# A change to a kernel

A Trainium2 kernel in Tile for eight cores. Each change is traced through the code before it is run; then its result is given, and at the end why.

## The inputs

From the reference program:

~~~python
D_MODEL = 1024
BATCH = 1
SEQ = 256
DEPTH = 1
N_MIXERS = 2
ATT_HEADS = 8
ATT_HEAD_DIM = D_MODEL // ATT_HEADS
MOBA_BLOCK = 256
MOBA_TOPK = 3
MOBA_QUERY_CHUNK = 32
MLSTM_HEADS = 8
MLSTM_DV = D_MODEL // MLSTM_HEADS
MLSTM_DQK = MLSTM_DV // 2
MLSTM_CHUNK = 64
GATE_SOFTCAP = 15.0
D_FF = 4 * D_MODEL
RMS_EPS = 1e-6
N_ATTN_LAYERS = (DEPTH + N_MIXERS - 1) // N_MIXERS
N_MLSTM_LAYERS = DEPTH // N_MIXERS
kernel_name = "hybrid_moba_mlstm_sandwich_block"
_drawn_inputs = setup_float32
def setup_float32(seed: int = 0) -> dict:
    key = jax.random.key(0)
    ks = jax.random.split(key, 16)
    f32 = jnp.float32
    def dense(k, shape):
        return jax.random.normal(k, shape, f32) * shape[-2] ** -0.5
    def gain(k, shape):
        return 1.0 + 0.05 * jax.random.normal(k, shape, f32)
    H = MLSTM_HEADS
    mlstm_in = 2 * H * MLSTM_DQK + 2 * H * MLSTM_DV + 2 * H
    i_bias = 0.1 * jax.random.normal(ks[13], (N_MLSTM_LAYERS, H), f32)
    f_bias = 3.0 + 0.5 * jax.random.normal(ks[14], (N_MLSTM_LAYERS, H), f32)
    return {
        "x": jax.random.normal(ks[0], (BATCH, SEQ, D_MODEL), f32),
        "norm_mix_pre": gain(ks[1], (DEPTH, D_MODEL)),
        "norm_mix_post": gain(ks[2], (DEPTH, D_MODEL)),
        "norm_ffn_pre": gain(ks[3], (DEPTH, D_MODEL)),
        "norm_ffn_post": gain(ks[4], (DEPTH, D_MODEL)),
        "w_up": dense(ks[5], (DEPTH, D_MODEL, D_FF)),
        "w_down": dense(ks[6], (DEPTH, D_FF, D_MODEL)),
        "attn_w_qkv": dense(ks[7], (N_ATTN_LAYERS, D_MODEL, 3 * ATT_HEADS * ATT_HEAD_DIM)),
        "attn_w_o": dense(ks[8], (N_ATTN_LAYERS, ATT_HEADS * ATT_HEAD_DIM, D_MODEL)),
        "mlstm_w_in": dense(ks[9], (N_MLSTM_LAYERS, D_MODEL, mlstm_in)),
        "mlstm_b_gates": jnp.concatenate([i_bias, f_bias], axis=-1),
        "mlstm_norm_h": gain(ks[10], (N_MLSTM_LAYERS, H * MLSTM_DV)),
        "mlstm_w_out": dense(ks[11], (N_MLSTM_LAYERS, H * MLSTM_DV, D_MODEL)),
    }
def setup_float32(seed=0):
    import zlib
    import numpy as np
    out = dict(_drawn_inputs(seed))
    spreads = {}
    factors = {}
    for name, (base, spread) in spreads.items():
        noise = np.random.default_rng([zlib.crc32(name.encode()), seed]).standard_normal(out[name].shape)
        drawn = base * np.exp(spread * noise) if base else spread * noise
        out[name] = __import__('jax').numpy.asarray(drawn.astype(out[name].dtype))
    for name, factor in factors.items():
        out[name] = (out[name] * factor).astype(out[name].dtype)
    return out
def setup_inputs():
    return {k: jnp.asarray(v).astype(jnp.bfloat16) for k, v in setup_float32(0).items()}
~~~

## The kernel

This version passes the check below.

~~~python
import ml_dtypes
import numpy as np
from concourse import bass, mybir
from concourse.kernels.custom_comms.operand import DstId, remote_transfer
from concourse.libnrt import PhysicalAddress
from concourse.replica_groups import get_dma_mask_from_physical, logical_to_physical_core_id
BF16 = mybir.dt.bfloat16
F32 = mybir.dt.float32
I32 = mybir.dt.int32
ALU = mybir.AluOpType
ACT = mybir.ActivationFunctionType
AX = mybir.AxisListType
ENG = mybir.EngineType
EPS = 1e-6
NEG = -1e30
GROUPS = [list(range(8))]
OUT = 10
def input_shard_spec():
    every = ("core_a", "core_b", "hbm")
    return {
        "w_up": (None, None, every),
        "w_down": (None, every, None),
        "attn_w_o": (None, every, None),
    }
def share(mask, c, n):
    engines = [e for e in range(16) if mask >> e & 1]
    return sum(1 << e for e in engines[c::n])
def kernel(tc, ins, outs):
    nc = tc.nc
    x, out = ins["x"][0], outs[0][0]
    wqkv, wo = ins["attn_w_qkv"][0], ins["attn_w_o"][0]
    wup, wdown = ins["w_up"][0], ins["w_down"][0]
    slopes = nc.inline_tensor(
        np.exp2(-np.arange(1, 9)).astype(ml_dtypes.bfloat16).reshape(8, 1), name="slopes"
    )
    with (
        tc.sbuf_pool(name="sb", bufs=1) as sb,
        tc.psum_pool(name="psa", bufs=4) as psa,
        tc.psum_pool(name="psb", bufs=3) as psb,
        tc.psum_pool(name="psw", bufs=1) as psw,
    ):
        u_all = [[sb.tile([128, 512], BF16, name=f"u_all{t}{d}") for d in range(2)] for t in range(2)]
        hT_all = [[sb.tile([128, 8, 16 * n], BF16, name=f"hT_all{t}{n}") for n in (2, 6)] for t in range(2)]
        y_all = [[sb.tile([128, n], BF16, name=f"y_all{t}{i}") for i, n in enumerate(ns)]
                 for t, ns in enumerate(((512, 512), (512, 256, 128, 128)))]
        out_all = [sb.tile([128, n, 512], BF16, name=f"out_all{i}") for i, n in enumerate((2, 1, 1))]
        warm = sb.tile([128, 512], BF16, name="warm")
        nc.vector.memset(warm[:], 0.0)
        with (
            tc.collective(
                replica_groups=GROUPS,
                sems=OUT + 3,
                shared_outs=[t[:] for t in (*u_all[0], *u_all[1], *hT_all[0], *hT_all[1], *y_all[0], *y_all[1], *out_all)],
            ) as cc,
            tc.manual_schedule(engines={ENG.PE, ENG.Activation, ENG.DVE, ENG.SP}),
        ):
            x_sb = [sb.tile([128, 2, 512], BF16, name=f"x_sb{i}") for i in range(2)]
            xr = x.rearrange("(tt p) d -> p tt d", p=128)
            wq_sb = [sb.tile([128, 8, 128], BF16, name=f"wq{j}") for j in range(3)]
            wq_r = wqkv.rearrange("(h p k) (j c) -> p h k j c", h=2, k=4, j=3)
            g1 = sb.tile([128, 2, 4], BF16, name="g1")
            sl = sb.tile([128, 1], BF16, name="sl")
            nc.vector.memset(sl[:], 0.0)
            xo = [sb.tile([128, 128], BF16, name=f"xo{t}") for t in range(2)]
            wo_sb = sb.tile([128, 1024], BF16, name="wo_sb")
            wup_sb = [sb.tile([128, n, 512], BF16, name=f"wup{n}") for n in (6, 2)]
            wdn_sb = [sb.tile([128, 4, n], BF16, name=f"wdn{i}") for i, n in enumerate((256, 256, 512))]
            gains = [sb.tile([128, 128], BF16, name=n) for n in ("gpost", "gfpre")]
            gpost, gfpre = gains
            nc.sync.dma_start(out=x_sb[0][:], in_=xr[:, :, :512])
            nc.scalar.dma_start(out=g1[:], in_=ins["norm_mix_pre"][0].rearrange("(h p k) -> p h k", h=2, k=4))
            nc.scalar.dma_start(out=x_sb[1][:], in_=xr[:, :, 512:])
            nc.scalar.preload_act_table_set("natural_log_exp_and_others")
            pid = nc.sync.partition_id()
            for j in range(3):
                for hf in range(2):
                    ks = slice(4 * hf, 4 * hf + 4)
                    nc.sync.dma_start(out=wq_sb[j][:, ks], in_=wq_r[:, hf, :, j, bass.ds(pid * 128, 128)])
                    if (j, hf) == (1, 0):
                        nc.sync.dma_start(out=sl[0:1, :], in_=slopes[bass.ds(pid, 1), :])
            nc.sync.dma_start(out=wo_sb[:], in_=wo)
            wup_r = wup.rearrange("(k q) f -> q k f", q=128)
            for k in range(0, 4, 2):
                nc.sync.dma_start(out=wup_sb[0][:, k:k + 2], in_=wup_r[:, k:k + 2])
            xo_r = x.rearrange("(u t) (e j) -> u e t j", u=2, e=8)
            for tt in range(2):
                nc.sync.dma_start(out=xo[tt][:], in_=xo_r[tt, :, bass.ds(pid * 16, 16), :])
            def load_gain(dst, name):
                nc.sync.dma_start(
                    out=dst[:],
                    in_=ins[name][0:1, :].rearrange("o (e j) -> e o j", e=8).broadcast_to([8, 16, 128]))
            load_gain(gpost, "norm_mix_post")
            load_gain(gfpre, "norm_ffn_pre")
            wdn_r = wdown.rearrange("(p c) d -> p c d", c=4)
            wps = psw.tile([128, 512], F32, name="wps")
            def fill(n, cols=256):
                for _ in range(n):
                    nc.tensor.matmul(wps[:, :cols], warm[:, :128], warm[:, :cols], start=True, stop=True)
            dif = sb.tile([128, 128], F32, name="dif")
            nc.gpsimd.iota(dif[:], pattern=[[1, 128]], base=0, channel_multiplier=-1,
                           allow_small_or_imprecise_dtypes=True)
            ident = sb.tile([128, 128], BF16, name="ident")
            nc.vector.tensor_single_scalar(ident[:], dif[:], 0.0, ALU.is_equal)
            identf = sb.tile([128, 128], F32, name="identf")
            nc.vector.tensor_single_scalar(identf[:], dif[:], 0.0, ALU.is_equal)
            ones = sb.tile([128, 128], BF16, name="ones")
            nc.vector.memset(ones[:], 1.0)
            epsb = sb.tile([128, 1], F32, name="epsb")
            nc.vector.memset(epsb[:], EPS)
            dsc = sb.tile([128, 2, 256], F32, name="dsc")
            dist = sb.tile([128, 2, 256], BF16, name="dist")
            for tt in range(2):
                n = 128 * (tt + 1)
                nc.gpsimd.iota(dsc[:, tt, :n], pattern=[[1, n]], base=-128 * tt, channel_multiplier=-1,
                               allow_small_or_imprecise_dtypes=True)
                nc.gpsimd.affine_select(out=dist[:, tt, :n], in_=dsc[:, tt, :n], compare_op=ALU.is_ge, fill=NEG,
                                        base=128 * tt, pattern=[[-1, n]], channel_multiplier=1)
            dscT = sb.tile([128, 128], F32, name="dscT")
            distT = sb.tile([128, 2, 128], BF16, name="distT")
            nc.gpsimd.iota(dscT[:], pattern=[[-1, 128]], base=0, channel_multiplier=1,
                           allow_small_or_imprecise_dtypes=True)
            nc.gpsimd.affine_select(out=distT[:, 1], in_=dscT[:], compare_op=ALU.is_ge, fill=NEG,
                                    base=0, pattern=[[1, 128]], channel_multiplier=-1)
            nc.gpsimd.iota(distT[:, 0], pattern=[[-1, 128]], base=-128, channel_multiplier=1,
                           allow_small_or_imprecise_dtypes=True)
            dii = sb.tile([128, 128], I32, name="dii")
            nc.gpsimd.iota(dii[:], pattern=[[1, 128]], base=0, channel_multiplier=-1)
            dii2 = sb.tile([128, 64, 2], I32, name="dii2")
            nc.gpsimd.iota(dii2[:], pattern=[[2, 64], [0, 2]], base=1, channel_multiplier=-1)
            bsum2 = sb.tile([128, 64, 2], F32, name="bsum2")
            dm31 = sb.tile([128, 64, 2], I32, name="dm31")
            bsump = sb.tile([128, 128], BF16, name="bsump")
            sel2 = sb.tile([128, 2, 16, 2], BF16, name="sel2")
            bsum = sb.tile([128, 128], F32, name="bsum")
            bsumb = sb.tile([128, 128], BF16, name="bsumb")
            dm15 = sb.tile([128, 128], I32, name="dm15")
            sel = sb.tile([128, 2, 32], BF16, name="sel")
            epsl = sb.tile([128, 1], F32, name="epsl")
            nc.vector.memset(epsl[:], EPS * 2.0 ** 40)
            dmask = sb.tile([128, 128], F32, name="dmask")
            nc.vector.tensor_scalar(dmask[:], identf[:], 31.5, -32.0, ALU.mult, ALU.add)
            F32R = mybir.dt.float32r
            def token_sum(dst, groups, rows):
                nc.tensor.matmul(dst, groups.bitcast(F32R), rows.bitcast(F32R), start=True, stop=True)
            def rsqrt_mean(dst, src, scratch, bias):
                nc.scalar.activation(scratch, src, ACT.Ln, bias=bias, scale=1.0 / 1024)
                nc.scalar.activation(dst, scratch, ACT.Exp, scale=-0.5)
            fill(5, 512)
            ss = sb.tile([128, 4], F32, name="ss")
            junk = sb.tile([128, 2, 1024], BF16, name="junk")
            g1f = sb.tile([128, 8], F32, name="g1f")
            xTp = [sb.tile([128, 2, 256], BF16, name=f"xT{k}") for k in range(4)]
            xT = [xTp[k // 2][:, k % 2] for k in range(8)]
            xview = [t[:].rearrange("p t (q k) -> p t k q", k=4) for t in x_sb]
            pts = [psa.tile([128, 2, 256], F32, name="pt", tag="a") for _ in range(4)]
            pt7 = psb.tile([128, 256], F32, name="pt7", tag="b")
            def transpose(ks):
                for k in ks:
                    for tt in range(2):
                        dst = pt7[:] if k == 7 else pts[k // 2][:, k % 2]
                        nc.tensor.matmul(dst[:, tt * 128:(tt + 1) * 128], xview[k // 4][:, tt, k % 4], ident[:],
                                         start=True, stop=True)
            def stat_act(tt, hf):
                nc.scalar.activation(junk[:, tt, 512 * hf:512 * hf + 512], x_sb[hf][:, tt],
                                     ACT.Square, scale=1.0 / 32, accum_out=ss[:, 2 * tt:2 * tt + 1])
            def stat_dve(tt, hf):
                nc.vector.tensor_tensor_reduce(
                    junk[:, tt, 512 * hf:512 * hf + 512], x_sb[hf][:, tt],
                    x_sb[hf][:, tt], 1.0, 1024 * EPS, ALU.mult, ALU.add,
                    accum_out=ss[:, 2 * tt + 1:2 * tt + 2])
            def evac_act(k):
                nc.scalar.activation(xT[k], pts[k // 2][:, k % 2], ACT.Copy, scale=g1f[:, k:k + 1])
            def evac_dve(k):
                nc.vector.tensor_tensor(xTp[k // 2][:], pts[k // 2][:],
                                        g1[:, k // 4, k % 4:k % 4 + 2].unsqueeze(2).broadcast_to([128, 2, 256]), ALU.mult)
            transpose(range(4))
            transpose(range(4, 8))
            stat_act(1, 0)
            stat_dve(0, 0)
            nc.gpsimd.tensor_copy(g1f[:], g1[:].rearrange("p h k -> p (h k)"))
            evac_dve(0)
            stat_act(0, 1)
            evac_act(2)
            evac_act(3)
            stat_dve(1, 1)
            evac_dve(4)
            rstd = sb.tile([128, 4], F32, name="rstd")
            sident = sb.tile([128, 128], BF16, name="sident")
            for tt in range(2):
                nc.scalar.activation(rstd[:, 2 + tt:3 + tt], ss[:, 2 * tt + 1:2 * tt + 2], ACT.Ln,
                                     bias=ss[:, 2 * tt:2 * tt + 1], scale=1.0 / 1024)
            rstb = sb.tile([128, 2, 2], BF16, name="rstb")
            nc.scalar.activation(rstd[:, 0:2], rstd[:, 2:4], ACT.Exp, scale=-0.5)
            nc.scalar.activation(rstb[:, 0], rstd[:, 2:4], ACT.Exp, scale=-0.5)
            evac_act(6)
            nc.vector.tensor_scalar(xT[7], pt7[:], g1f[:, 7:8], None, ALU.mult)
            nc.vector.tensor_tensor(rstb[:, 1], rstd[:, 0:2], rstb[:, 0], ALU.subtract)
            nc.vector.tensor_single_scalar(dm15[:], dii[:], 15, ALU.bitwise_and)
            nc.vector.memset(sel[:], 0.0)
            nc.vector.tensor_single_scalar(bsum[:], dm15[:], 0, ALU.is_equal)
            qps = psb.tile([128, 256], F32, name="qps", tag="b")
            kps = [psb.tile([128, 128], F32, name=f"kps{t}", tag="b") for t in range(2)]
            rps = wps[:, :256]
            sc1 = psa.tile([128, 256], F32, name="sc1", tag="a")
            sc0 = psa.tile([128, 128], F32, name="sc0", tag="a")
            st1 = psa.tile([128, 2, 128], F32, name="st1", tag="a")
            st0 = psa.tile([128, 128], F32, name="st0", tag="a")
            def query(ks):
                for k in ks:
                    nc.tensor.matmul(qps[:], wq_sb[0][:, k], xT[k], start=k == 0, stop=k == 6)
            query((0, 1, 2, 3))
            query((4, 5))
            def key(hf, tt):
                for k in range(4 * hf, 4 * hf + 4):
                    nc.tensor.matmul(kps[tt][:], wq_sb[1][:, k], xT[k][:, tt * 128:(tt + 1) * 128],
                                     start=k == 0, stop=k == 7)
            key(0, 0)
            slps = psb.tile([128, 1], F32, name="slps", tag="b")
            nc.tensor.matmul(slps[:], ones[:], sl[:], start=True, stop=True)
            nc.vector.tensor_scalar(sident[:], ident[:], slps[:], None, ALU.mult)
            for tt in range(2):
                for hl in range(2):
                    nc.tensor.matmul(rps[:, tt * 128:(tt + 1) * 128],
                                     rstb[:, hl, tt:tt + 1].broadcast_to([128, 128]),
                                     ident[:], start=hl == 0, stop=hl == 1)
            query((7, 6))
            key(0, 1)
            key(1, 0)
            key(1, 1)
            nc.tensor.matmul(sc0[:], sident[:], dist[:, 0, :128], start=True, stop=False)
            nc.tensor.matmul(st0[:], sident[:], distT[:, 1], start=True, stop=False)
            rB = sb.tile([128, 256], F32, name="rB")
            nc.scalar.copy(rB[:], rps)
            qT = sb.tile([128, 256], BF16, name="qT")
            kT = sb.tile([128, 256], BF16, name="kT")
            v = sb.tile([128, 2, 128], BF16, name="v")
            nc.vector.scalar_tensor_tensor(qT[:], qps[:], 128.0 ** -0.5, rB[:], ALU.mult, ALU.mult)
            for tt in range(2):
                ts = slice(128 * tt, 128 * tt + 128)
                nc.vector.tensor_tensor(kT[:, ts], kps[tt][:], rB[:, ts], ALU.mult)
            vps = [psb.tile([128, 128], F32, name=f"vps{t}", tag="b") for t in range(2)]
            def value(tt, ks):
                for k in ks:
                    nc.tensor.matmul(vps[tt][:], xT[k][:, tt * 128:(tt + 1) * 128], wq_sb[2][:, k],
                                     start=k == 0, stop=k == 7)
            value(0, range(4))
            nc.tensor.matmul(sc0[:], qT[:, :128], kT[:, :128], start=False, stop=True)
            nc.tensor.matmul(st0[:], kT[:, :128], qT[:, :128], start=False, stop=False)
            nc.tensor.matmul(sc1[:], sident[:], dist[:, 1], start=True, stop=False)
            nc.tensor.matmul(st1[:], sident[:], distT[:], start=True, stop=False)
            nc.tensor.matmul(sc1[:], qT[:, 128:], kT[:], start=False, stop=True)
            value(0, range(4, 8))
            pT = wup_sb[1][:].rearrange("p k (a b) -> p (k a) b", b=128)
            nmax = sb.tile([128, 2], BF16, name="nmax")
            for tt, sc in ((0, sc0), (1, sc1)):
                if tt == 1:
                    nc.vector.tensor_copy(bsumb[:], bsum[:])
                    for j in range(2):
                        nc.vector.tensor_single_scalar(
                            sel[:, j, 16 * j:16 * j + 16], dm15[:, 16 * j:16 * j + 16], 0, ALU.is_equal)
                    nc.vector.tensor_scalar(v[:, 0], vps[0][:], rstd[:, 0:1], None, ALU.mult)
                nc.vector.tensor_reduce(nmax[:, tt:tt + 1], sc[:], AX.X, ALU.max, negate=True)
            nm = [nmax[:, tt:tt + 1].broadcast_to([128, 128]) for tt in range(2)]
            nc.tensor.matmul(st0[:], nm[0], ident[:], start=False, stop=True)
            value(1, range(8))
            nc.scalar.activation(pT[:, 0], st0[:], ACT.Exp)
            nc.vector.tensor_scalar(v[:, 1], vps[1][:], rstd[:, 1:2], None, ALU.mult)
            rl = sb.tile([128, 2], F32, name="rl")
            oT = sb.tile([128, 256], BF16, name="oT")
            uo = [[sb.tile([128, 512], BF16, name=f"uo{t}{d}") for d in range(2)] for t in range(2)]
            lps = psb.tile([128, 2], F32, name="lps", tag="b")
            def scale_dve(dst, src, tt):
                nc.vector.tensor_scalar(dst, src, rl[:, tt:tt + 1], None, ALU.mult)
            def scale_act(dst, src, tt):
                nc.scalar.activation(dst, src, ACT.Copy, scale=rl[:, tt:tt + 1])
            def attend(tt):
                ops = psb.tile([128, 128], F32, name=f"ops{tt}", tag="b")
                for sc in range(tt + 1):
                    nc.tensor.matmul(ops[:], v[:, sc], pT[:, tt + sc], start=sc == 0, stop=sc == tt)
                for sc in range(tt + 1):
                    nc.tensor.matmul(lps[:, tt:tt + 1], pT[:, tt + sc], ones[:, 0:1],
                                     start=sc == 0, stop=sc == tt)
                nc.scalar.copy(oT[:, tt * 128:(tt + 1) * 128], ops[:])
                if tt == 0:
                    nc.vector.reciprocal(rl[:, 0:1], lps[:, 0:1])
            def project_out(tt, dd):
                for i, (lo, hi) in enumerate(((0, 288), (288, 512)) if tt == 0 else ((0, 512),)):
                    pool, tag = (psb, "b") if (tt, dd, i) == (0, 1, 1) else (psa, "a")
                    yps = pool.tile([128, hi - lo], F32, name="yps", tag=tag)
                    nc.tensor.matmul(yps[:], oT[:, tt * 128:(tt + 1) * 128], wo_sb[:, dd * 512 + lo:dd * 512 + hi],
                                     start=True, stop=True)
                    scale = (scale_act, scale_dve)[i if tt == 0 else dd]
                    scale(uo[tt][dd][:, lo:hi], yps[:], tt)
                sem = cc.sems[2 if tt else dd]
                inc = cc.remote_dma_broadcast_einops(
                    u_all[tt][dd][:], uo[tt][dd][:], remote_sem=sem,
                    rearrange="R (S p) d -> S (R p) d")
                if tt == 0:
                    cc.wait_inc(sem, inc, acquire=[u_all[0][dd][:]])
                elif dd == 1:
                    cc.wait_inc(sem, 2 * inc, acquire=[t[:] for t in u_all[1]])
            attend(0)
            nc.tensor.matmul(st1[:, 0], kT[:, :128], qT[:, 128:], start=False, stop=False)
            nc.tensor.matmul(st1[:, 1], kT[:, 128:], qT[:, 128:], start=False, stop=False)
            nc.tensor.matmul(st1[:, 0], nm[1], ident[:], start=False, stop=False)
            nc.tensor.matmul(st1[:, 1], nm[1], ident[:], start=False, stop=True)
            nc.scalar.activation(pT[:, 1:3], st1[:], ACT.Exp)
            project_out(0, 0)
            project_out(0, 1)
            attend(1)
            nc.sync.dma_start(out=wup_sb[1][:], in_=wup_r[:, 6:])
            nc.vector.reciprocal(rl[:, 1:2], lps[:, 1:2])
            for dd in range(2):
                project_out(1, dd)
            gpf = sb.tile([128, 128], BF16, name="gpf")
            nc.vector.scalar_tensor_tensor(gpf[:], gpost[:], 2.0 ** 20, gfpre[:], ALU.mult, ALU.mult)
            fill(1)
            nc.scalar.copy(wup_sb[0][0:1, 4, 0:1], uo[1][0][0:1, 0:1])
            nc.sync.dma_start(out=wup_sb[0][:, 4:6], in_=wup_r[:, 4:6])
            tp = [psb.tile([128, 128], F32, name=f"tp{t}", tag="b") for t in range(2)]
            tot = psb.tile([128, 2], F32, name="tot", tag="b")
            st = sb.tile([128, 4], F32, name="st")
            jk = sb.tile([128, 128], BF16, name="jk")
            rr = sb.tile([128, 2, 2], F32, name="rr")
            ups, ug, d1 = {}, {}, {}
            hT = [sb.tile([128, 128], BF16, name=f"hT{t}") for t in range(2)]
            def rank_sum(name, parts):
                total = psa.tile([128, 128], F32, name=name, tag="a")
                for g in range(4):
                    for j in range(2):
                        col = 128 * (2 * (g % 2) + j)
                        nc.tensor.matmul(total[32 * g:32 * g + 32], sel[:, j], parts[g // 2][:, col:col + 128],
                                         start=j == 0, stop=j == 1)
                return total
            def rank_sum2(name, parts):
                total = psa.tile([128, 128], F32, name=name, tag="a")
                for j in range(2):
                    for g in range(4):
                        part, col = parts[j], 128 * g
                        if j == 1 and len(parts) == 4 and g >= 2:
                            part, col = parts[g], 0
                        nc.tensor.matmul(total[32 * g:32 * g + 32], sel2[:, j].rearrange("k p j -> k (p j)"),
                                         part[:, col:col + 128], start=j == 0, stop=j == 1)
                return total
            def project(tt):
                nc.scalar.activation(jk[:], ups[tt][:], ACT.Square, accum_out=st[:, tt:tt + 1])
                ug[tt] = sb.tile([128, 128], BF16, name=f"ug{tt}")
                nc.vector.tensor_tensor(ug[tt][:], ups[tt][:], gpf[:], ALU.mult)
            def rms(tt):
                token_sum(tot[:, tt:tt + 1], bsum[:], st[:, tt:tt + 1])
                nc.scalar.activation(rr[:, tt, 1:2], tot[:, tt:tt + 1], ACT.Ln, bias=epsl[:], scale=2.0 ** 30)
                d1[tt] = sb.tile([128, 128], BF16, name=f"d1{tt}")
                nc.scalar.activation(d1[tt][:], dmask[:], ACT.Exp, scale=rr[:, tt, 1:2])
            def gather(tt):
                nc.tensor.matmul(tp[tt][:], ug[tt][:], d1[tt][:], start=False, stop=True)
                for w in range(2):
                    cols = slice(0, 32) if w == 0 else slice(32, 128)
                    copy = nc.vector.tensor_copy if tt == 0 else nc.scalar.copy
                    copy(hT[tt][:, cols], tp[tt][:, cols])
                    sem = cc.sems[3 + 2 * tt + w]
                    inc = cc.remote_dma_broadcast_einops(
                        hT_all[tt][w][:], hT[tt][:, cols], remote_sem=sem, repeat="R p f -> S p R f")
                    cc.wait_inc(sem, inc, acquire=[hT_all[tt][w][:]])
            h = [sb.tile([128, 128], F32, name=f"h{t}") for t in range(2)]
            e3 = sb.tile([128, 2, 2], F32, name="e3")
            def residual(tt):
                nc.scalar.activation(rr[:, tt, 0:1], rr[:, tt, 1:2], ACT.Exp, scale=-0.5)
                ug2 = sb.tile([128, 128], F32, name=f"ugp{tt}")
                nc.vector.scalar_tensor_tensor(ug2[:], ups[tt][:], 2.0 ** 20, gpost[:], ALU.mult, ALU.mult)
                nc.vector.scalar_tensor_tensor(h[tt][:], ug2[:], rr[:, tt, 0:1], xo[tt][:], ALU.mult, ALU.add)
            ups[0] = rank_sum("ups0", u_all[0])
            project(0)
            xg = [sb.tile([128, 128], BF16, name=f"xg{t}") for t in range(2)]
            for tt in range(2):
                nc.vector.tensor_tensor(xg[tt][:], xo[tt][:], gfpre[:], ALU.mult)
            fill(3)
            rms(0)
            fill(3)
            nc.vector.tensor_copy(wdn_sb[0][0:1, 0, 0:1], d1[0][0:1, 0:1])
            nc.sync.dma_start(out=wdn_sb[0][:], in_=wdn_r[:, :, :256])
            for tt in range(2):
                nc.tensor.matmul(tp[tt][:], xg[tt][:], ident[:], start=True, stop=False)
            gather(0)
            ups[1] = rank_sum("ups1", u_all[1])
            project(1)
            nc.vector.tensor_single_scalar(dm31[:], dii2[:], 31, ALU.bitwise_and)
            nc.vector.tensor_single_scalar(bsum2[:], dm31[:], 2, ALU.is_lt)
            nc.vector.tensor_copy(bsump[:].rearrange("k (g p j) -> k g p j", g=4, j=2),
                                  bsumb[:].rearrange("k (j g p) -> k g p j", g=4, j=2))
            nc.vector.memset(sel2[:], 0.0)
            for j in range(2):
                nc.vector.tensor_copy(sel2[:, j, :, j], sel[:, 0, :16])
            fill(2)
            rms(1)
            residual(0)
            fill(4)
            st2 = sb.tile([128, 2, 2], BF16, name="st2")
            hp = [sb.tile([128, 128], F32, name=f"hp{t}") for t in range(2)]
            gfp = sb.tile([128, 128], BF16, name="gfp")
            def next_half():
                gather(1)
                residual(1)
                nc.scalar.copy(wdn_sb[1][0:1, 0, 0:1], hT[1][0:1, 64:65])
                nc.sync.dma_start(out=wdn_sb[1][:], in_=wdn_r[:, :, 256:512])
                for c in range(0, 512, 256):
                    nc.sync.dma_start(out=wdn_sb[2][:, :, c:c + 256], in_=wdn_r[:, :, 512 + c:768 + c])
                gf_v = ins["norm_ffn_post"][0:1, :].rearrange("o (j g c) -> j g o c", j=2, g=4)
                for j in range(2):
                    nc.sync.dma_start(out=gfp[j::2], in_=gf_v[j].broadcast_to([4, 16, 128]))
                for j in range(2):
                    for tt in range(2):
                        nc.sync.dma_start(out=hp[tt][j::2], in_=h[tt][64 * j:64 * j + 64])
            y = [[sb.tile([128, 512], BF16, name=f"y{t}{d}") for d in range(2)] for t in range(2)]
            wv = [t[:].rearrange("p k (q c) -> p k c q", c=4) for t in wup_sb]
            aT = [sb.tile([128, 4, 128], BF16, name=f"aT{t}") for t in range(2)]
            for tt in range(2):
                aps = [(psb if c < 2 + tt else psa).tile([128, 128], F32, name="aps", tag="b" if c < 2 + tt else "a")
                       for c in range(4)]
                for w in range(2):
                    for c in range(4):
                        if (tt, w, c) == (0, 0, 3):
                            next_half()
                        for e in (range(2), range(2, 8))[w]:
                            i = 16 * (e - 2 * w)
                            nc.tensor.matmul(aps[c][:], wv[e // 6][:, e % 6, c], hT_all[tt][w][:, :, i:i + 16],
                                             start=e == 0, stop=e == 7)
                for c in range(4):
                    r = sb.tile([128, 128], F32, name=f"r{tt}{c}")
                    nc.scalar.activation(r[:], aps[c][:], ACT.Relu)
                    nc.vector.tensor_tensor(aT[tt][:, c], r[:], r[:], ALU.mult)
                if tt == 0:
                    for u in range(2):
                        nc.scalar.activation(jk[:], h[u][:], ACT.Square, accum_out=st[:, 2 + u:3 + u])
                    nc.vector.tensor_copy(st2[:, 0], st[:, 2:4])
                    nc.vector.tensor_tensor(st2[:, 1], st[:, 2:4], st2[:, 0], ALU.subtract)
            toth = psa.tile([128, 2], F32, name="toth", tag="a")
            for hl in range(2):
                nc.tensor.matmul(toth[:], bsump[:], st2[:, hl], start=hl == 0, stop=hl == 1)
            nc.vector.tensor_scalar(e3[:, 0], toth[:], 1.0 / 1024, EPS, ALU.mult, ALU.add)
            nc.vector.scalar_tensor_tensor(e3[:, 1], e3[:, 0], EPS, e3[:, 0], ALU.mult, ALU.mult)
            for tt in range(2):
                for dd in range(2):
                    banks = [(0, 256), (256, 512)]
                    if (tt, dd) == (1, 1):
                        banks = [(0, 256), (256, 384), (384, 512)]
                    for lo, hi in banks:
                        yps = psa.tile([128, hi - lo], F32, name="yps", tag="a")
                        col = dd * 512 + lo
                        wd, col = (wdn_sb[col // 256], col % 256) if col < 512 else (wdn_sb[2], col - 512)
                        for c in range(4):
                            nc.tensor.matmul(yps[:], aT[tt][:, c], wd[:, c, col:col + hi - lo],
                                             start=c == 0, stop=c == 3)
                        if lo == 0 or hi == 384:
                            nc.vector.tensor_copy(y[tt][dd][:, lo:hi], yps[:])
                        else:
                            nc.scalar.copy(y[tt][dd][:, lo:hi], yps[:])
                    pieces = banks if (tt, dd) == (1, 1) else ((0, 512),)
                    for i, (lo, hi) in enumerate(pieces):
                        k = dd + i
                        sem = cc.sems[7 + tt + k // 2]
                        inc = cc.remote_dma_broadcast_einops(
                            y_all[tt][k][:], y[tt][dd][:, lo:hi], remote_sem=sem,
                            rearrange="R (S p) d -> S (R p) d")
                        if k % 2:
                            cc.wait_inc(sem, inc * 2, acquire=[t[:] for t in y_all[tt][k - 1:k + 1]])
            s3 = sb.tile([128, 2, 4], F32, name="s3")
            o = [sb.tile([128, 128], BF16, name=f"o{t}") for t in range(2)]
            zps, zg = {}, {}
            def total(tt):
                if tt == 0:
                    zps[0] = rank_sum2("zps", y_all[0])
                else:
                    zps[1] = rank_sum2("zps", y_all[1])
            def square(tt):
                nc.scalar.activation(jk[:], zps[tt][:], ACT.Square, accum_out=s3[:, tt, 0:1])
                zg[tt] = sb.tile([128, 128], F32, name=f"zg{tt}")
                nc.vector.tensor_tensor(zg[tt][:], zps[tt][:], gfp[:], ALU.mult)
            def mean(tt):
                tot3 = psb.tile([128, 1], F32, name="tot3", tag="b")
                token_sum(tot3[:], bsum2[:].rearrange("k a b -> k (a b)"), s3[:, tt, 0:1])
                nc.scalar.activation(s3[:, tt, 3:4], tot3[:], ACT.Ln, bias=e3[:, 1, tt:tt + 1], scale=1.0 / 1024)
            def norm(tt):
                nc.scalar.activation(s3[:, tt, 2:3], s3[:, tt, 3:4], ACT.Exp, scale=-0.5)
                nc.vector.scalar_tensor_tensor(o[tt][:], zg[tt][:], s3[:, tt, 2:3], hp[tt][:], ALU.mult, ALU.add)
            total(0)
            square(0)
            mean(0)
            norm(0)
            total(1)
            square(1)
            mean(1)
            norm(1)
            for t, cols in ((y[1][0], (0,)), (y[1][1], (0, 256, 384))):
                for c in cols:
                    nc.gpsimd.memset(t[0:1, c:c + 1], 0.0)
            for arm in tc.SwitchCoreId([ENG.Pool], n=128):
                first = arm.logical - arm.logical % 8
                phys = [logical_to_physical_core_id(first + r, node_id_4=0, trn_type="TRN2") for r in range(8)]
                root = PhysicalAddress.from_phys(phys[0])
                masks = [get_dma_mask_from_physical(q, phys[0]) for q in phys]
                r = arm.logical % 8
                for tt in range(2):
                    buf, g = (0, r // 4) if tt == 0 else (1 + r // 4, 0)
                    row = 32 * (r % 4)
                    cc.remote_dma_fused([
                        remote_transfer(
                            dst_ids=[DstId(rid=root.rid, pnc=root.pnc)],
                            dma_engine_mask=share(masks[r], i, 4),
                            remote_sem=cc.sems[OUT + buf].sem,
                            src=o[tt][32 * i:32 * i + 32],
                            dst=out_all[buf][row:row + 32, g, 128 * i:128 * i + 128])
                        for i in range(4)])
                if r == 0:
                    for buf, ms in enumerate((masks, masks[:4], masks[4:])):
                        cc.wait_inc(cc.sems[OUT + buf], sum(m.bit_count() for m in ms), acquire=[out_all[buf][:]])
            with tc.If(pid == 0):
                halves = out.rearrange("(u g q) (h c) -> u (q h) g c", u=2, g=2, h=2)
                nc.sync.dma_start(out=halves[0], in_=out_all[0][:])
                for g in range(2):
                    nc.sync.dma_start(out=halves[1][:, g:g + 1], in_=out_all[1 + g][:])
~~~

## The check

Each version is built for the chip and then run in the instruction-level simulator with its race detector on. The run must end, and the outputs must be finite and agree with the reference within bounds. A version can fail by a data race, a semaphore race, a deadlock, NaN or inf, wrong values, a read of memory that it has not written, or a refusal by the build. The simulator fills memory that was never written with NaN and refuses most reads of bytes that still belong to an earlier tile. Tile gives a tile its slot at its first write; tiles of one tag take their slots in the order in which the code first writes them, while other ready work may be reordered; a deadlock over slots is found when the kernel is built.

## Change 1, to the kernel above

~~~diff
--- before.py
+++ after.py
@@ -76,7 +76,7 @@
                 for hf in range(2):
                     ks = slice(4 * hf, 4 * hf + 4)
                     nc.sync.dma_start(out=wq_sb[j][:, ks], in_=wq_r[:, hf, :, j, bass.ds(pid * 128, 128)])
-                    if (j, hf) == (1, 0):
+                    if (j, hf) == (1, 1):
                         nc.sync.dma_start(out=sl[0:1, :], in_=slopes[bass.ds(pid, 1), :])
             nc.sync.dma_start(out=wo_sb[:], in_=wo)
             wup_r = wup.rearrange("(k q) f -> q k f", q=128)
@@ -215,18 +215,18 @@
                     nc.tensor.matmul(kps[tt][:], wq_sb[1][:, k], xT[k][:, tt * 128:(tt + 1) * 128],
                                      start=k == 0, stop=k == 7)
             key(0, 0)
-            slps = psb.tile([128, 1], F32, name="slps", tag="b")
-            nc.tensor.matmul(slps[:], ones[:], sl[:], start=True, stop=True)
-            nc.vector.tensor_scalar(sident[:], ident[:], slps[:], None, ALU.mult)
             for tt in range(2):
                 for hl in range(2):
                     nc.tensor.matmul(rps[:, tt * 128:(tt + 1) * 128],
                                      rstb[:, hl, tt:tt + 1].broadcast_to([128, 128]),
                                      ident[:], start=hl == 0, stop=hl == 1)
             query((7, 6))
+            slps = st0[:, 0:1]
+            nc.tensor.matmul(slps, ones[:], sl[:], start=True, stop=True)
             key(0, 1)
             key(1, 0)
             key(1, 1)
+            nc.vector.tensor_scalar(sident[:], ident[:], slps, None, ALU.mult)
             nc.tensor.matmul(sc0[:], sident[:], dist[:, 0, :128], start=True, stop=False)
             nc.tensor.matmul(st0[:], sident[:], distT[:, 1], start=True, stop=False)
             rB = sb.tile([128, 256], F32, name="rB")
~~~

### Trace

1. Hunks in order.
   - The `sl[0:1, :]` load on the SP queue moves from after `(1, 0)` to after `(1, 1)`, one `wq_sb[1]` load later.
   - The tile `slps` (`psb`, tag "b") is removed, with its matmul and the `sident` write that followed `key(0, 0)`.
   - `slps = st0[:, 0:1]` (`psa`, tag "a", F32 [128,1]) is written by PE after `query((7, 6))`.
   - The DVE `sident` write is now placed after `key(1, 1)`.

2. Is `sl` still written before it is read? `nc.vector.memset(sl[:], 0.0)` fills all 128 rows, and the DMA then puts the slope in row 0. Both come before the matmul in the code, so Tile gives the matmul a wait on each and gives the DMA a wait on the memset. The load's source and destination are unchanged. On SP it now sits behind `wq_sb[1][:, 4:8]`. Nothing on SP before it waits for `sident` or `slps`, so the later load can only delay PE.

3. Operands of the moved matmul: the stationary one is `ones` [128,128] BF16, the moving one is `sl` [128,1] BF16, and the output is [128,1] F32 in PSUM. Its sum over partitions is slope plus 127 zeros, hence the slope on every output row. `ones` is filled by a DVE memset well before. `slps` is already an access pattern, and both uses dropped the `[:]`. No later line names `slps`. The `tensor_scalar` has `ident` in SBUF as its tensor and a [128,1] F32 PSUM pointer scalar, the same kinds as before.

4. Slots of tag "a", 4 buffers. `pts[0..3]` hold them first. The first-write order was `sc0, st0, sc1, st1` and is now `st0, sc0, sc1, st1`. Can the first write of `st0` find no slot? The `pts` tiles are freed by `evac_dve(0)`, `evac_act(2)` and `evac_act(3)`, `evac_dve(4)`, and `evac_act(6)`. All stand before the query matmuls in the code and depend only on transposes, gains and, through ACT and DVE queue order, the statistics. None waits on `slps` or `sident`. Four freed slots serve four tiles.

5. Slots of tag "b", 3 buffers. Before: `pt7, qps, kps0, slps, kps1, vps0, vps1, ops0, lps`. Now `slps` is gone. `pt7`, `qps` and `kps0` fill three. `kps1`, first written in `key(0, 1)`, takes `pt7`'s slot, freed by the DVE write of `xT[7]`, which is ahead on DVE. `vps0` needs one of `qps` (freed by `qT`) or `kps0` (freed by the first `kT`); `vps1` takes the next. `ops0` follows with `kps1`'s slot after the second `kT`, and `lps` with `vps0`'s after `v[:, 0]`. Those DVE reads need only `rB` and finished key and query sums, so no cycle forms.

6. Engine order. On DVE, the instruction before `sident` is the `bsum` compare and the one after is `qT`; the hunk moves the line past PE work only, so DVE order is unchanged. On PE the order is rstd broadcasts, `query((7, 6))`, the slope matmul, three key groups, then `sc0` and `st0` with `sident`. The slope matmul waits for `sl` only, beyond its slot and constants. DVE then waits for it, and PE waits for DVE at `sc0`; none points backwards.

7. Does the bias matmul on `st0` clobber `slps` too early? `nc.tensor.matmul(st0[:], sident[:], distT[:, 1], start=True, stop=False)` writes column 0. It reads `sident`, whose writer is the very instruction that reads `slps`; the data wait orders the write after the read. The same wait keeps PE out of that bank during the DVE read: the intervening key matmuls write `kps0` and `kps1`, which are other banks.

8. Accumulation bits. The Trainium skill's PSUM page says a first matmul clears the bits across its whole 2 KiB bank and quadrants, then overwrites. Could the slope remain in `st0`? The slope group opens and closes in one matmul; the later `start=True` covers all 128 columns and overwrites column 0. The slope matmul's clear touches only `st0`'s bank, so open `qps`, `kps0` and `kps1` sums keep their bits. `query` has already closed at `k == 6`.

9. Reads of unwritten bytes: DVE reads just column 0, written on all 128 partitions. The first full read of `st0` is the `pT[:, 0]` exponential, after the bias, score and `nm[0]` matmuls.

10. Weighing: no fault was found. The riskiest access is the temporary slope in `st0`, closed by the `st0` bias matmul depending on `sident` and starting with `start=True`. Values should be the same as before, so a pass is expected.

Verdict before the run: it passes the check (chance of passing: 94 in 100).

### Result

The version passed the check.

## Why change 1 passed

A near version deadlocked:

~~~text
concourse.bass_interp.DeadlockException: Deadlock detected!
Tile slps_294 (needed by I-295, InstMatmult from kernel.py::226) is waiting for a slot of tag 'b' of pool 'psb' (bufs=3); all of that tag's slots are held by kps0_268, kps1_269, qps_267.
If the tiles on a line above must be live at the same time, raise bufs= for their tag or give some of them another tag.
Core 0, ins I-296, InstMatmult from kernel.py::215 deadlocked waiting for instruction I-295, InstMatmult from kernel.py::226 to start in instruction I-296
Core 0, ins I-297, InstMatmult from kernel.py::215 deadlocked waiting for instruction I-296, InstMatmult from kernel.py::215 to start in instruction I-297
[cut]
~~~

From that version to this one:

~~~diff
--- before.py
+++ after.py
@@ -222,9 +222,10 @@
                                      ident[:], start=hl == 0, stop=hl == 1)
             query((7, 6))
+            slps = st0[:, 0:1]
+            nc.tensor.matmul(slps, ones[:], sl[:], start=True, stop=True)
             key(0, 1)
-            slps = psb.tile([128, 1], F32, name="slps", tag="b")
-            nc.tensor.matmul(slps[:], ones[:], sl[:], start=True, stop=True)
             key(1, 0)
             key(1, 1)
+            nc.vector.tensor_scalar(sident[:], ident[:], slps, None, ALU.mult)
             nc.tensor.matmul(sc0[:], sident[:], dist[:, 0, :128], start=True, stop=False)
             nc.tensor.matmul(st0[:], sident[:], distT[:, 1], start=True, stop=False)
@@ -234,5 +235,4 @@
             kT = sb.tile([128, 256], BF16, name="kT")
             v = sb.tile([128, 2, 128], BF16, name="v")
-            nc.vector.tensor_scalar(sident[:], ident[:], slps[:], None, ALU.mult)
             nc.vector.scalar_tensor_tensor(qT[:], qps[:], 128.0 ** -0.5, rB[:], ALU.mult, ALU.mult)
             for tt in range(2):
~~~

The place most likely to break is the slot for the slope's [128,1] sum.

In the near version `slps` was a fourth tile of tag "b" (`bufs=3`), first written after `key(0, 1)`. The message says its matmul waits for a slot while `kps0`, `kps1` and `qps` hold all three. Those tiles are released only after the DVE reads that make `qT` and `kT`. There the `sident` write, which needs `slps`, stood directly before `qT` on DVE (and below the `sc0` and `st0` matmuls that read `sident`, a second fault that the message does not report), and the key matmuls that finish `kps1` stood behind the `slps` matmul on PE (the message shows the `key` matmuls waiting for I-295). So PE waited for slots that only later PE and DVE work could free.

This version takes no slot of tag "b" for the slope: `slps = st0[:, 0:1]` borrows a column of a tag "a" tile, whose four slots are freed by the evacuations of `pts`. None of those evacuations needs `slps`.

The borrowed column is safe because `nc.tensor.matmul(st0[:], sident[:], distT[:, 1], start=True, stop=False)` reads `sident`, hence waits for the DVE read of `slps`, and its `start=True` overwrites column 0.

The deciding rule, in-order slots with `bufs=3` together with the written order that `tc.manual_schedule` keeps on DVE, comes from the check's statement of the slot order, the code and the message.

On a chip. No chip run of this version is shown, and a pass in the simulator leaves that open.

The trace in hindsight. Steps 4, 5 and 7 decided it: tag "a" has four freed slots, tag "b" loses a claimant, and `sident` orders the reuse of `st0`.

Step 6 is right that "DVE order is unchanged" and that "the hunk moves the line past PE work only": the crossed lines are the `rps`, `query` and `key` matmuls, all PE, so both statements stand on recount. Step 5's sequence also recounts: `kps1` takes `pt7`'s slot, `vps0` and `vps1` those of `qps` and `kps0`.

Step 5 is false where it says that those DVE reads "need only `rB` and finished key and query sums": `qT` stands behind the `sident` write on DVE and so also needs the slope matmul, and `v[:, 0]`, which frees `vps0`, needs the value sum and stands behind the first `nmax` reduction. No cycle follows, because the slope matmul needs no slot of tag "b". Step 8 is false where it calls `qps`, `kps0` and `kps1` open: at the slope matmul only `kps0` is, since `qps` has closed, as the step itself says, and `kps1` is first written after it. The pass settles the doubts over slots and over column 0; the timing effect of the later `sl` load is not run.

To carry over. When a temporary PSUM result moves in a kernel with few slots per tag, check that at least one holder of that tag can be freed without the waiting instruction; if it borrows another tile's column, check that the tile's next write depends on the temporary's last read.
